# Per-head inverse RMS of the HGRN2 output, computed on GpSimd as a power with a constant exponent tile

A Trainium2 kernel in raw Bass, reviewed for correctness before it was run.

## The reference

~~~python
import jax, jax.numpy as jnp
from jax import lax
import numpy as np
D_MODEL = 1024
BATCH = 1
SEQ = 512
DEPTH = 2
N_MIXERS = 2
NORM_EPS = 1e-6
MLA_HEADS = 8
MLA_Q_LORA = 384
MLA_KV_LORA = 256
MLA_NOPE = 128
MLA_ROPE = 64
MLA_V = 128
ROPE_THETA = 10000.0
ATTN_QBLOCK = 128
HG_HEADS = 8
HG_DK = D_MODEL // HG_HEADS
HG_DV = D_MODEL // HG_HEADS
HG_CHUNK = 64
PEER_HEADS = 8
PEER_NKEYS = 128
PEER_EXPERTS = PEER_NKEYS * PEER_NKEYS
PEER_QDIM = 256
PEER_HALF = PEER_QDIM // 2
PEER_TOPK = 16
PEER_TBLOCK = 128
kernel_name = 'hybrid_mla_hgrn2_peer'
def _rmsnorm(x, g):
    xf = x.astype(jnp.float32)
    y = xf * lax.rsqrt(jnp.mean(xf * xf, axis=-1, keepdims=True) + NORM_EPS)
    return (y * g.astype(jnp.float32)).astype(x.dtype)
def _rope_tables(positions):
    inv = ROPE_THETA ** (-jnp.arange(0, MLA_ROPE, 2, dtype=jnp.float32) / MLA_ROPE)
    ang = positions.astype(jnp.float32)[..., None] * inv
    return jnp.cos(ang), jnp.sin(ang)
def _rope(x, cos, sin):
    x1, x2 = jnp.split(x.astype(jnp.float32), 2, axis=-1)
    return jnp.concatenate([x1 * cos - x2 * sin, x2 * cos + x1 * sin], axis=-1).astype(x.dtype)
def _mla(h, cos, sin, w_in, q_norm, w_q_up, kv_norm, w_kv_up, w_out):
    B, S, _ = h.shape
    z = h @ w_in
    c_q = z[..., :MLA_Q_LORA]
    c_kv = z[..., MLA_Q_LORA:MLA_Q_LORA + MLA_KV_LORA]
    k_rope = _rope(z[..., MLA_Q_LORA + MLA_KV_LORA:], cos, sin)
    q = (_rmsnorm(c_q, q_norm) @ w_q_up).reshape(B, S, MLA_HEADS, MLA_NOPE + MLA_ROPE)
    q_nope = q[..., :MLA_NOPE]
    q_rope = _rope(q[..., MLA_NOPE:], cos[:, :, None], sin[:, :, None])
    kv = (_rmsnorm(c_kv, kv_norm) @ w_kv_up).reshape(B, S, MLA_HEADS, MLA_NOPE + MLA_V)
    k_nope = kv[..., :MLA_NOPE]
    v = kv[..., MLA_NOPE:]
    scale = (MLA_NOPE + MLA_ROPE) ** -0.5
    nb = S // ATTN_QBLOCK
    qn_b = (q_nope * scale).reshape(B, nb, ATTN_QBLOCK, MLA_HEADS, MLA_NOPE).swapaxes(0, 1)
    qr_b = (q_rope * scale).reshape(B, nb, ATTN_QBLOCK, MLA_HEADS, MLA_ROPE).swapaxes(0, 1)
    starts = jnp.arange(nb, dtype=jnp.int32) * ATTN_QBLOCK
    kpos = jnp.arange(S, dtype=jnp.int32)
    def block(args):
        qn, qr, start = args
        s = (jnp.einsum('bqhd,bkhd->bhqk', qn, k_nope)
             + jnp.einsum('bqhr,bkr->bhqk', qr, k_rope)).astype(jnp.float32)
        qpos = start + jnp.arange(ATTN_QBLOCK, dtype=jnp.int32)
        mask = kpos[None, :] <= qpos[:, None]
        s = jnp.where(mask, s, -jnp.inf)
        p = jax.nn.softmax(s, axis=-1).astype(v.dtype)
        return jnp.einsum('bhqk,bkhd->bqhd', p, v)
    o = lax.map(block, (qn_b, qr_b, starts))
    o = o.swapaxes(0, 1).reshape(B, S, MLA_HEADS * MLA_V)
    return o @ w_out
def _hgrn2(h, lb, w_in, out_norm, w_out):
    B, S, _ = h.shape
    F = HG_HEADS * HG_DK
    E = HG_HEADS * HG_DV
    z = h @ w_in
    q_pre = z[..., :F]
    f_pre = z[..., F:2 * F]
    i_in = z[..., 2 * F:2 * F + E]
    g_pre = z[..., 2 * F + E:]
    f = lb + (1.0 - lb) * jax.nn.sigmoid(f_pre.astype(jnp.float32))
    log_f = jnp.log(f)
    k = 1.0 - f
    q = jax.nn.silu(q_pre.astype(jnp.float32))
    v = i_in.astype(jnp.float32)
    nc = S // HG_CHUNK
    def chunks(t, d):
        return t.reshape(B, nc, HG_CHUNK, HG_HEADS, d).transpose(1, 0, 3, 2, 4)
    causal = jnp.tril(jnp.ones((HG_CHUNK, HG_CHUNK), dtype=bool))[:, :, None]
    def step(state, inp):
        qc, kc, vc, lfc = inp
        b = jnp.cumsum(lfc, axis=2)
        o_inter = jnp.einsum('bhtd,bhde->bhte', qc * jnp.exp(b), state)
        diff = b[:, :, :, None, :] - b[:, :, None, :, :]
        decay = jnp.where(causal, jnp.exp(jnp.where(causal, diff, 0.0)), 0.0)
        a = jnp.einsum('bhtd,bhsd,bhtsd->bhts', qc, kc, decay)
        o_intra = jnp.einsum('bhts,bhse->bhte', a, vc)
        b_last = b[:, :, -1:, :]
        state = (jnp.exp(b_last[:, :, 0, :])[..., None] * state
                 + jnp.einsum('bhsd,bhse->bhde', kc * jnp.exp(b_last - b), vc))
        return state, o_inter + o_intra
    state0 = jnp.zeros((B, HG_HEADS, HG_DK, HG_DV), jnp.float32)
    _, o = lax.scan(step, state0, (chunks(q, HG_DK), chunks(k, HG_DK), chunks(v, HG_DV), chunks(log_f, HG_DK)))
    o = o.transpose(1, 0, 3, 2, 4).reshape(B, S, HG_HEADS, HG_DV)
    o = o * lax.rsqrt(jnp.mean(o * o, axis=-1, keepdims=True) + NORM_EPS)
    o = o.reshape(B, S, E) * out_norm.astype(jnp.float32) * jax.nn.silu(g_pre.astype(jnp.float32))
    return o.astype(h.dtype) @ w_out
def _peer(h, w_q, sub_keys, u, v):
    B, S, D = h.shape
    xb = h.reshape(B * S // PEER_TBLOCK, PEER_TBLOCK, D)
    def block(xt):
        q = (xt @ w_q).reshape(PEER_TBLOCK, PEER_HEADS, 2, PEER_HALF)
        s = jnp.einsum('thpd,hpnd->thpn', q, sub_keys).astype(jnp.float32)
        s1, i1 = lax.top_k(s[:, :, 0], PEER_TOPK)
        s2, i2 = lax.top_k(s[:, :, 1], PEER_TOPK)
        cand = (s1[..., :, None] + s2[..., None, :]).reshape(PEER_TBLOCK, PEER_HEADS, PEER_TOPK * PEER_TOPK)
        cidx = (i1[..., :, None] * PEER_NKEYS + i2[..., None, :]).reshape(PEER_TBLOCK, PEER_HEADS, PEER_TOPK * PEER_TOPK)
        top, pos = lax.top_k(cand, PEER_TOPK)
        eidx = jnp.take_along_axis(cidx, pos, axis=-1)
        gates = jax.nn.softmax(top, axis=-1)
        act = jax.nn.gelu(jnp.einsum('td,thkd->thk', xt, u[eidx]).astype(jnp.float32), approximate=False)
        return jnp.einsum('thk,thkd->td', (gates * act).astype(xt.dtype), v[eidx])
    return lax.map(block, xb).reshape(B, S, D)
def setup_inputs(seed: int = 0) -> dict:
    key = jax.random.key(seed)
    ks = jax.random.split(key, 20)
    n_a = (DEPTH + N_MIXERS - 1) // N_MIXERS
    n_b = DEPTH // N_MIXERS
    F = HG_HEADS * HG_DK
    E = HG_HEADS * HG_DV
    def nrm(k, shape, scale):
        return jax.random.normal(k, shape, jnp.float32) * scale
    def gain(k, shape):
        return 1.0 + 0.02 * jax.random.normal(k, shape, jnp.float32)
    return {
        'x': nrm(ks[0], (BATCH, SEQ, D_MODEL), 1.0),
        'positions': jnp.broadcast_to(jnp.arange(SEQ, dtype=jnp.int32), (BATCH, SEQ)),
        'ln_mix': gain(ks[1], (DEPTH, D_MODEL)),
        'ln_ffn': gain(ks[2], (DEPTH, D_MODEL)),
        'ln_final': gain(ks[3], (D_MODEL,)),
        'mla_w_in': nrm(ks[4], (n_a, D_MODEL, MLA_Q_LORA + MLA_KV_LORA + MLA_ROPE), D_MODEL ** -0.5),
        'mla_q_norm': gain(ks[5], (n_a, MLA_Q_LORA)),
        'mla_w_q_up': nrm(ks[6], (n_a, MLA_Q_LORA, MLA_HEADS * (MLA_NOPE + MLA_ROPE)), MLA_Q_LORA ** -0.5),
        'mla_kv_norm': gain(ks[7], (n_a, MLA_KV_LORA)),
        'mla_w_kv_up': nrm(ks[8], (n_a, MLA_KV_LORA, MLA_HEADS * (MLA_NOPE + MLA_V)), MLA_KV_LORA ** -0.5),
        'mla_w_out': nrm(ks[9], (n_a, MLA_HEADS * MLA_V, D_MODEL), (MLA_HEADS * MLA_V) ** -0.5),
        'hg_w_in': nrm(ks[10], (n_b, D_MODEL, 2 * F + 2 * E), D_MODEL ** -0.5),
        'hg_lb': nrm(ks[11], (DEPTH, F), 0.5),
        'hg_out_norm': gain(ks[12], (n_b, E)),
        'hg_w_out': nrm(ks[13], (n_b, E, D_MODEL), E ** -0.5),
        'peer_w_q': nrm(ks[14], (DEPTH, D_MODEL, PEER_HEADS * PEER_QDIM), D_MODEL ** -0.5),
        'peer_sub_keys': nrm(ks[15], (DEPTH, PEER_HEADS, 2, PEER_NKEYS, PEER_HALF), PEER_HALF ** -0.5),
        'peer_u': nrm(ks[16], (DEPTH, PEER_EXPERTS, D_MODEL), D_MODEL ** -0.5),
        'peer_v': nrm(ks[17], (DEPTH, PEER_EXPERTS, D_MODEL), (PEER_HEADS * PEER_TOPK) ** -0.5),
    }
def reference(x, positions, ln_mix, ln_ffn, ln_final, mla_w_in, mla_q_norm, mla_w_q_up, mla_kv_norm,
              mla_w_kv_up, mla_w_out, hg_w_in, hg_lb, hg_out_norm, hg_w_out, peer_w_q, peer_sub_keys,
              peer_u, peer_v):
    cos, sin = _rope_tables(positions)
    p = jax.nn.softmax(hg_lb.astype(jnp.float32), axis=0)
    lb_all = jnp.cumsum(p, axis=0) - p[0:1]
    h = x
    for i in range(DEPTH):
        j = i // N_MIXERS
        hn = _rmsnorm(h, ln_mix[i])
        if i % N_MIXERS == 0:
            h = h + _mla(hn, cos, sin, mla_w_in[j], mla_q_norm[j], mla_w_q_up[j], mla_kv_norm[j],
                         mla_w_kv_up[j], mla_w_out[j])
        else:
            h = h + _hgrn2(hn, lb_all[i], hg_w_in[j], hg_out_norm[j], hg_w_out[j])
        h = h + _peer(_rmsnorm(h, ln_ffn[i]), peer_w_q[i], peer_sub_keys[i], peer_u[i], peer_v[i])
    return _rmsnorm(h, ln_final)
_drawn_inputs = setup_inputs
def setup_inputs(seed=0):
    import zlib
    import numpy as np
    out = dict(_drawn_inputs(seed))
    spreads = {}
    factors = {'ln_mix': 3.158,
     'ln_ffn': 41.147,
     'ln_final': 9.027,
     'mla_q_norm': 8.0,
     'mla_kv_norm': 8.0,
     'hg_out_norm': 18.052}
    for name, (base, spread) in spreads.items():
        noise = np.random.default_rng([zlib.crc32(name.encode()), seed]).standard_normal(out[name].shape)
        drawn = base * np.exp(spread * noise) if base else spread * noise
        out[name] = __import__('jax').numpy.asarray(drawn.astype(out[name].dtype))
    for name, factor in factors.items():
        out[name] = (out[name] * factor).astype(out[name].dtype)
    return out
~~~

## The kernel before

This version produced NaN or inf:

~~~text
NonfiniteError: arena has 128 nonfinite elements, 100%
~~~

Parts that the change does not touch are left out, as marked.

~~~python
from contextlib import ExitStack
import numpy as np
import concourse.bass as bass
from concourse import mybir
ALU = mybir.AluOpType
ACT = mybir.ActivationFunctionType
AX = mybir.AxisListType
F32 = mybir.dt.float32
F32R = mybir.dt.float32r
BF16 = mybir.dt.bfloat16
F16 = mybir.dt.float16
I32 = mybir.dt.int32
U32 = mybir.dt.uint32
P = 128
SEQ, DM = 512, 1024
TT = SEQ // P
KC = DM // P
HEADS = 8
EPS = 1e-6
Q_LORA, KV_LORA, NOPE, ROPE = 384, 256, 128, 64
QC, VC = Q_LORA // P, KV_LORA // P
Q_TILES = HEADS + HEADS * ROPE // P
PARTNER = [lane ^ 16 for lane in range(32)]
ATT_SCALE = float(NOPE + ROPE) ** -0.5
THETA = 10000.0
NKEYS, TOPK = 128, 16
HK = HEADS * TOPK
AHEAD = 3
OUT_EARLY = [(0, 0), (0, 1), (1, 0), (1, 1), (0, 2), (0, 3)]
LEVELS = 7
STAIRS = 8 * TOPK + 8
LOWEST = -3.0e38
SMALLEST_F = 2.0 ** -63
INV_2PI = 1.0 / (2.0 * np.pi)
ROUNDER = 12582912.0
TWO_PI = [6.28125, 0.0019350051879882812]
TWO_PI.append(2.0 * np.pi - TWO_PI[0] - TWO_PI[1])
PI_BELOW = 3.1415925
RING = 4
APART = 2
AFTER_VALUES = (TT - 1, *range(TT - 1))
GF = 4
GG = NKEYS // GF
DENSE_T = TT - 1
D = DENSE_T * P
FAR = TT - 1
QUADS = D // 4
HALF_QUADS = 8
HALF_TOK = 4 * HALF_QUADS
HALVES = QUADS // HALF_QUADS
ROWS = 6
EARLY_ROWS = 4
ACTS_EARLY = 3
FIRST_GATHER = 12
FIRST_DVE_LOW = 36
ROUTES_AT = 38
FIRST_QUAD, END_QUAD = 41, 118
FAR_STEPS = NKEYS - 6
STREAM = [("z", 6), ("q_up", 5), ("k_up", 2), ("v_up", 2), ("mla_out", 8),
# ... lines 60 to 62 left out
BASE, N_TILES = {}, 0
# ... lines 64 to 66 left out
C_ID, C_ONE, C_CAUSAL, C_INV, C_SGN, C_COLS = 0, 128, 256, 512, 513, 514
G_NAMES = [("mix0", KC), ("ffn0", KC), ("mix1", KC), ("ffn1", KC), ("q", QC), ("kv", VC), ("out", KC),
           ("lb0", KC), ("lb1", KC)]
G_AT, G_COLS = {}, 0
# ... lines 71 to 73 left out
ARENA = 26304
M_SAME, M_LEVEL = SEQ, SEQ + P
M_IOTA = M_LEVEL + LEVELS * SEQ // 2
M_PAIR, M_COLS = M_IOTA + P, M_IOTA + P + 2 * TOPK
TIME = [*range(SEQ // 2), *range(SEQ - P - 1, SEQ // 2 - 1, -1), *range(SEQ - 1, SEQ - P - 1, -1)]
GATE_UNIT = 4096.0
# ... lines 80 to 120 left out
LAST_GATE = [8 * HEADS - k for k in (12, 11, 10, 8, 6, 4, 3, 2)]
# ... lines 122 to 161 left out
    def eight(name, last_tile, frees, banks=tuple(range(8))):
        for n in range(8):
            b.add((name, n), frees, last_tile if n == 7 else None, banks)
    norm(0)
    for m in range(6):
        b.add(("z", m), "dve" if m == 5 else "act", BASE["z"] + m)
        if m in (3, 5):
            b.add(("zss", m // 5), "sum")
    for m in range(Q_TILES):
        end = 3 * m + 2
        last = end % 8 == 7 or m == Q_TILES - 1
        b.add(("q_up", m), "act" if m < HEADS else "dve", BASE["q_up"] + end // 8 if last else None)
    for m in range(8):
        end = 2 * m + 1
        b.add(("k_up", m), "act", BASE["k_up"] + end // 8 if end % 8 == 7 else None)
    for n in range(8):
        b.add(("v_up", n), "act", BASE["v_up"] + VC - 1 if n == 7 else None, (3, 4, 5, 6, 7))
        if n == 1:
            for k in range(AHEAD):
                b.add(("s", k), "exp", None, (0, 1, 2, 3))
    for n in range(AHEAD, 4 * HEADS + AHEAD + 1):
        if n < 4 * HEADS:
            b.add(("s", n), "exp", None, (0, 1, 2, 3))
        if AHEAD <= n < 4 * HEADS + AHEAD:
            b.add(("pT", n - AHEAD), "act", None, (4, 5))
        if n > AHEAD and (n - AHEAD) % 4 == 0:
            b.add(("o", (n - AHEAD) // 4 - 1), "dve", None, (6, 7))
    after_heads = (0, 1, 2, 3, 4, 6, 5, 7)
    eight("mla_out", BASE["mla_out"] + 7, "dve", after_heads)
    def peer(layer):
        banks = tuple(range(8)) if layer else after_heads
        norm(2 * layer + 1, banks)
        for n in range(17):
            if n < 16:
                b.add((f"pq{layer}", n), "act", BASE[f"pq{layer}"] + n, banks)
            if n >= 1:
                b.add((f"sc{layer}", n - 1), "act", None, banks)
        for n in range(2 * DENSE_T):
            if n == 0:
                b.under[layer] = [b.last[bank] for bank in range(4)]
            b.add((f"v{layer}", n), "dve", BASE[f"v{layer}"] + NKEYS - 1 if n == 2 * DENSE_T - 1 else None,
                  (4, 5, 6, 7, 0, 1))
    peer(0)
    norm(2)
    for n in range(8):
        b.add(("hg_q", n), "act", BASE["hg_q"] + n)
    for n in range(8):
        b.add(("hg_f", n), "act", BASE["hg_f"] + n)
    eight("hg_i", BASE["hg_i"] + 7, "act", (2, 3, 6, 0, 1, 4, 5, 7))
    for what, h, p in recurrence():
        if what == "a":
            b.add(("a", h, p), "dve", None, (0, 1))
        elif what == "gate":
            if p == 0:
                b.add(("hg_g", h), "gate", BASE["hg_g"] + h, (6,))
        elif what not in ("values", "project"):
            b.add((what, h), *{"turn": ("turn", None, (4,)), "kd": ("kd", None, (4,)), "st": ("state", None, (5,)),
                               "ho": ("act", None, (7,))}[what])
    eight("hg_out", BASE["hg_out"] + 7, "dve", (0, 1, 2, 3, 6, 7, 5, 4))
    peer(1)
    return b
def model(nc, x, pos, consts, masks, gains, fgain, frows, mla_t, hg_t, pq_t, keys_t, u_t, u_rows, v_t, out):
    jobs = plan()
    ctx = ExitStack()
    with ctx:
        def sb(name, shape, dt=F32):
            return ctx.enter_context(nc.sbuf_tensor(name, shape, dt))
        sems = {}
        def sem(name):
            if name not in sems:
                sems[name] = ctx.enter_context(nc.semaphore(name))
            return sems[name]
        acts_dram = nc.dram_tensor("acts_dram", [NKEYS, P, D], F32, kind="Internal").ap()
        gates_dram = nc.dram_tensor("gates_dram", [GG, P, HALVES, GF, HALF_TOK], F32, kind="Internal").ap()
        PS = ctx.enter_context(nc.psum_tensor("PS", [P, 8, 512], F32))
        w_raw = sb("w_raw", [P, RING, 1024])
        w_hi = sb("w_hi", [P, RING, 1024], F32R)
        w_lo = sb("w_lo", [P, RING, 1024], F32R)
        x_hi = sb("x_hi", [P, KC, SEQ], F32R)
        x_lo = sb("x_lo", [P, KC, SEQ], F32R)
        resid = sb("resid", [P, TT, DM])
        const = sb("const", [P, C_COLS])
        mask_bits = sb("mask_bits", [P, M_COLS], mybir.dt.uint16)
        mask = mask_bits[:, :].bitcast(BF16)
        gain = sb("gain", [P, G_COLS])
        stat = sb("stat", [P, 16])
        arena = sb("arena", [P, ARENA])
        row_rec, row_bias, row_sum = (
            [stat[:, AHEAD * n + k:AHEAD * n + k + 1] for k in range(AHEAD)] for n in range(1, 4))
        ident = const[:, C_ID:C_ID + P]
        ones = const[:, C_ONE:C_ONE + P]
        causal = [const[:, C_CAUSAL + P * n:C_CAUSAL + P * (n + 1)] for n in range(2)]
        keep = mask[:, 0:SEQ]
        iota_pairs = mask[:, M_IOTA:M_PAIR].rearrange("p (e w) -> p e w", w=2)
        pair16 = mask[:, M_PAIR:M_COLS].rearrange("p (a w) -> p a w", w=2)
        same_place = mask[:, M_SAME:M_SAME + P]
        def f32(ap):
            return ap.bitcast(F32)
        def cut(offset, *shape):
            n = int(np.prod(shape))
            ap = arena[:, offset:offset + n]
            if len(shape) == 1:
                return ap
            names = "abcd"[:len(shape)]
            return ap.rearrange(f"p ({' '.join(names)}) -> p {' '.join(names)}", **dict(zip(names, shape)))
        zT = cut(0, 5, SEQ)
        cosT, sinT = cut(3584, SEQ), cut(4096, SEQ)
        tmp = cut(4608, 4, SEQ)
        qn, kn = cut(6656, HEADS, SEQ), cut(10752, HEADS, SEQ)
        qr, kr = cut(14848, 4, SEQ), [cut(16896, SEQ), cut(2560, SEQ)]
        vtok = cut(17408, TT, DM)
        pT = cut(21504, 2, TT, SEQ)
        prob = cut(0, AHEAD, SEQ)
        posi = tmp[:, 1, :].bitcast(I32)
        scaled = cut(22176, TT, DM)
        act_st = cut(0, RING, D)
        act_ld = cut(RING * D, RING, D)
        keysT = cut(0, 16, NKEYS)
        gate_st = cut(3072, 2, GG, GF, HALF_TOK)
        gate_ld = cut(3072, 2, HALVES, GF, HALF_TOK)
        cand = cut(3072, HEADS, STAIRS)
        hot = cut(4160, TOPK * HK // 2).bitcast(F16).rearrange("p (a n) -> p a n", a=TOPK)
        list_ids = cut(5184, 256).bitcast(F16).rearrange("p (s a h w) -> p s a h w", s=2, a=TOPK, h=HEADS)
        place = cut(5440, HK).bitcast(F16).rearrange("p (s n) -> p s n", s=2)
        scores = cut(7168, 4, TT, NKEYS)
        qT = cut(9216, 2, SEQ)
        row_id = cut(10496, HK)
        val = cut(11264, TT, 16, TOPK)
        ixu = cut(12288, TT, 16, TOPK).bitcast(U32)
        top = cut(13312, TT, HEADS, TOPK)
        halfu = cut(5568, 3, HK).bitcast(U32)
        halff = cut(5952, 3, HK)
        posu = halfu[:, 2, :]
        ids = cut(14464, 2, TT, HK)
        gsum = cut(15488, 32)
        row_at = cut(15520, HK).bitcast(U32)
        far_act, far_gelu, far_w = cut(15648, HK), cut(15776, HK), cut(15904, HK)
        routeT = cut(16032, 4 * D).bitcast(F16).rearrange("p (n t w) -> p n t w", n=4, w=2)
        onehot1 = cut(17568, 1024).bitcast(F16).rearrange("p (o t e) -> p o t e", o=2, t=8)
        same2 = cut(18592, 512).bitcast(F16).rearrange("p (t e) -> p t e", t=8)
        onehot2 = cut(19104, 2048).bitcast(F16).rearrange("p (o n t e) -> p o n t e", o=2, n=2, t=8)
        product = cut(17568, RING, D)
        far_gain = cut(17568, DM)
        far_x = cut(21152, DM)
        row = [cut(22176 + DM * n, DM) for n in range(EARLY_ROWS)]
        row += [cut(11264 + DM * n, DM) for n in range(ROWS - EARLY_ROWS)]
        gk, gq, gb, gg_, gv = (cut(4096 * n, HEADS, SEQ) for n in range(5))
        def of_halves(ap, first, second, step, count, inner, size):
            return bass.AP(ap.tensor, ap.offset + first,
                           [list(ap.ap[0]), [second - first, 2], [step, count], [inner, size]])
        def level_keys(ap, m):
            return of_halves(ap, 0, SEQ // 2 + m, 2 * m, P // m, 1, m)
        def level_queries(ap, m):
            return of_halves(ap, m, SEQ // 2, 2 * m, P // m, 1, m)
        def backward(ap):
            n = ap.shape[-1]
            return bass.AP(ap.tensor, ap.offset + n - 1, [list(ap.ap[0]), [-1, n]])
        vrec = gv.rearrange("p a b -> p (a b)").rearrange("p (t d) -> p t d", t=TT)
        R0 = 20480
        e_all, diff, xx = cut(R0, 2, SEQ), cut(R0 + 1024, 2, SEQ), cut(R0 + 2048, 2, SEQ)
        kdec, kdT = cut(R0 + 3072, SEQ), cut(R0 + 3584, TT, P)
        a_sb = cut(R0 + 4096, 2, SEQ)
        state = cut(R0 + 5120, 3, P)
        lbt = cut(26272, 4, KC)
        head_sum, rstd = (cut(25984 + 32 * n, HEADS, TT) for n in range(2))
        final_gain = cut(0, DM)
        final = cut(1024, TT, DM)
        ps_ready, tile_used = sem("ps_ready"), sem("tile_used")
        freed = {who: sem(f"{who}_freed") for who in ("act", "dve", "exp", "state", "kd", "sum", "turn", "gate")}
        hi_ready, pool_low, dve_low = sem("hi_ready"), sem("pool_low"), sem("dve_low")
        landed = [sem(f"landed{n}") for n in range(RING)]
        x_in = [sem(f"x_in{t}") for t in range(TT)]
        act_stored = [sem(f"act_stored{n}") for n in range(RING)]
        act_loaded = [sem(f"act_loaded{n}") for n in range(RING)]
        gate_stored = [sem(f"gate_stored{n}") for n in range(2)]
        gate_loaded = [sem(f"gate_loaded{n}") for n in range(2)]
        row_in = [sem(f"row_in{n}") for n in range(ROWS)]
        gelu_done = sem("gelu_done")
        gate_moved = sem("gate_moved")
        gates_made = sem("gates_made")
        onehots = sem("onehots")
        def tile_order(k):
            return AFTER_VALUES if k in (2, 4) else tuple(range(TT))
        def chunked(ap):
            return ap.rearrange("p (c t) -> p c t", t=P)
        def PSb(key):
            return PS[:, jobs.bank[key], :]
        def ready(eng, key):
            name, count = jobs.ready[key]
            eng.wait_ge(sem(name), count)
        def free(ins, key):
            return ins.then_inc(freed[jobs.frees[key][0]], 1)
        def was_freed(eng, key):
            frees, count = jobs.frees[key]
            eng.wait_ge(freed[frees], count)
        def wait_low(eng, n):
            by_pool, by_dve = lows_before(n)
            if low_by_dve(n):
                eng.wait_ge(dve_low, by_dve + 1)
            else:
                eng.wait_ge(pool_low, by_pool + 1)
        def row_landed(eng, layer, k):
            per_layer = len(range(k % ROWS, 2 * HK, ROWS))
            eng.wait_ge(row_in[k % ROWS], 16 * (per_layer * layer + k // ROWS + 1))
        def row_consumed(eng, layer, k):
            if k < HK:
                eng.wait_ge(sem("dotted"), HK * layer + k + 1)
            else:
                eng.wait_ge(sem("far_added"), HK * layer + k - HK + 1)
        def scaling(n):
            return PS[:, 2 + n % 2, :]
        def scaling_used(eng, n):
            if n >= 0 and n % 8 == 0:
                eng.wait_ge(sem("k_decayed"), n // 8 + 1)
            elif n >= 0:
                eng.wait_ge(sem("level_x"), n // 8 * LEVELS + n % 8)
        def product_at(ap, c):
            r, col = (c % RING % 2) * 4, D if c % RING < 2 else 0
            return ap[:, r:r + DENSE_T, col:col + P]
        u_at, v_at = u_rows, v_t.rearrange("l c p d -> (l c p) d")
        blocks = {
            "z": mla_t, "pq0": pq_t[0], "u0": u_t[0], "v0": v_t[0], "hg_q": hg_t, "pq1": pq_t[1],
            "u1": u_t[1], "v1": v_t[1],
        }
        block = ctx.enter_context(nc.Block())
        @block.sync
        def _(sp):
            def load_tile(n, src, slot):
                if n >= RING:
                    wait_low(sp, n - RING)
                sp.dma_start(w_raw[:, slot, :], src).then_inc(landed[slot], 16)
            def load_range(name, count, first=0):
                tiles = blocks[name]
                for k in range(first, first + count):
                    load_tile(BASE[name] + k, tiles[k], (BASE[name] + k) % RING)
            for t in range(TT):
                sp.dma_start(resid[:, t, :], x[t * P:(t + 1) * P, :]).then_inc(x_in[t], 16)
            sp.dma_start(gain[:, :], gains).then_inc(sem("gain_in"), 16)
            load_range("z", 2)
            sp.dma_start(const[:, P:C_COLS], consts[:, P:C_COLS]).then_inc(sem("const_in"), 16)
            sp.dma_start(posi, pos.partition_broadcast(P)).then_inc(sem("pos_in"), 16)
            load_range("z", 21, 2)
            sp.dma_start(mask_bits[:, :], masks).then_inc(sem("mask_in"), 16)
            def experts(layer):
                u, v = blocks[f"u{layer}"], blocks[f"v{layer}"]
                bu, bv = BASE[f"u{layer}"], BASE[f"v{layer}"]
                load_range(f"pq{layer}", RING)
                was_freed(sp, ("mla_out", 7) if layer == 0 else ("hg_out", 7))
                sp.dma_start(keysT, keys_t[layer]).then_inc(sem("keys_in"), 16)
                sp.dma_start(far_gain, frows[layer:layer + 1, :].partition_broadcast(P))\
                    .then_inc(sem("far_gain_in"), 16)
                load_range(f"pq{layer}", 16 - RING, RING)
                def store_gates(h):
                    sp.wait_ge(gate_moved, 4 + QUADS * layer + HALF_QUADS * (h + 1))
                    sp.dma_start(
                        gates_dram[:, :, h].rearrange("g p f t -> p g (f t)"),
                        gate_st[:, h % 2].rearrange("p g f t -> p g (f t)")).then_inc(gate_stored[h % 2], 16)
                def load_act(c):
                    sp.wait_ge(act_stored[c % RING], 16 * (NKEYS // RING * layer + c // RING + 1))
                    if c >= RING:
                        sp.wait_ge(sem("product_made"), NKEYS * layer + c - RING + 1)
                    sp.dma_start(act_ld[:, c % RING, :], acts_dram[c]).then_inc(act_loaded[c % RING], 16)
                def load_gates(g):
                    if g >= 2:
                        sp.wait_ge(sem("product_made"), NKEYS * layer + GF * (g - 1))
                    sp.dma_start(gate_ld[:, g % 2].rearrange("p h f t -> p (h f t)"),
                                 gates_dram[g].rearrange("p h f t -> p (h f t)")).then_inc(gate_loaded[g % 2], 16)
                stored = 0
                for s in range(2 * NKEYS + 8):
                    if s < NKEYS:
                        load_tile(bu + s, u[s], (bu + s) % RING)
                    elif s < 2 * NKEYS:
                        load_tile(bv + s - NKEYS, v[s - NKEYS], (bv + s - NKEYS) % RING)
                    if stored < HALVES and quads_before(s - 5) >= HALF_QUADS * (stored + 1):
                        store_gates(stored)
                        stored += 1
                    if s == NKEYS - 1:
                        for b in range(2):
                            sp.wait_ge(gate_stored[b], 16 * (HALVES // 2) * (layer + 1))
                        load_gates(0)
                        load_gates(1)
                    for c in range(act_loads_before(s), act_loads_before(s + 1)):
                        if c % GF == 2 and 1 <= c // GF < GG - 1:
                            load_gates(c // GF + 1)
                        load_act(c)
            experts(0)
            load_range("hg_q", 40)
            experts(1)
            sp.wait_ge(sem("final_free"), 1)
            sp.dma_start(final_gain, fgain.partition_broadcast(P)).then_inc(sem("fgain_in"), 16)
            for i, t in enumerate(tile_order(4)):
                for half in range(2):
                    w = slice(half * 512, half * 512 + 512)
                    sp.wait_ge(sem("final_made"), 2 * i + half + 1)
                    sp.dma_start(out[t * P:(t + 1) * P, w], final[:, t, w]).then_inc(sem("out_done"), 16)
            sp.wait_ge(sem("out_done"), 32 * TT)
        @block.gpsimd
        def _(pool):
            def lows(first, end):
                for n in range(first, end):
                    pool.wait_ge(hi_ready, n + 1)
                    pool.tensor_tensor(w_lo[:, n % RING, :], w_raw[:, n % RING, :], f32(w_hi[:, n % RING, :]),
                                       ALU.subtract).then_inc(pool_low, 1)
            def gather(layer, first, end):
                for k in range(first, end):
                    if k >= ROWS:
                        row_consumed(pool, layer, k - ROWS)
                    elif layer:
                        row_consumed(pool, layer - 1, 2 * HK - 1)
                    at = row_at[:, k % HK:k % HK + 1]
                    pool.indirect_dma_start(row[k % ROWS], None, u_at if k < HK else v_at,
                                            bass.IndirectOffsetOnAxis(ap=at, axis=0))\
                        .then_inc(row_in[k % ROWS], 16)
            def gathers(layer):
                bu = BASE[f"u{layer}"]
                pool.wait_ge(sem("row_at"), layer + 1)
                pool.wait_ge(sem("far_scaled"), layer + 1)
                gather(layer, 0, EARLY_ROWS)
                lows(bu + FIRST_GATHER, bu + FIRST_DVE_LOW)
                pool.wait_ge(sem("routed"), layer + 1)
                gather(layer, EARLY_ROWS, 2 * HK)
            def take_diff(n):
                h, k = divmod(n, 8)
                if n >= 2:
                    pool.wait_ge(sem("level_exp"), n - 1)
                d = diff[:, n % 2, :]
                half, b = SEQ // 2, gb[:, h, :]
                if k == 0:
                    ins = pool.tensor_tensor(of_halves(d, 0, half, P, 2, 1, P),
                                             of_halves(b, P - 1, half, P, 2, 0, P),
                                             of_halves(b, 0, half, P, 2, 1, P), ALU.subtract)
                else:
                    m = P >> k
                    ins = pool.tensor_tensor(of_halves(d, 0, half, 2 * m, P // m, 1, 2 * m),
                                             of_halves(b, 0, half, 2 * m, P // m, 1, 2 * m),
                                             of_halves(b, m - 1, half + m, 2 * m, P // m, 0, 2 * m), ALU.subtract)
                ins.then_inc(sem("level_diff"), 1)
            lows(0, BASE["u0"] + FIRST_GATHER)
            gathers(0)
            lows(BASE["hg_q"], BASE["hg_g"] + 2)
            def head_roots(h):
                pool.wait_ge(sem("head_sq"), h + 1)
                pool.tensor_tensor(rstd[:, h, :], head_sum[:, h, :], head_sum[:, 0, :], ALU.pow)\
                    .then_inc(sem("head_rstd"), 1)
            pool.wait_ge(sem("cumulated"), HEADS)
            for n in range(8 * HEADS):
                take_diff(n)
                if n % 8 == 0 and n >= 16:
                    head_roots(n // 8 - 2)
                if n in (6, 9, 11):
                    lows(BASE["hg_g"] + n // 3, BASE["hg_g"] + n // 3 + 1) if n < 11 else                         lows(BASE["hg_g"] + RING, BASE["hg_g"] + RING + 1)
                elif n >= 16 and n % 8 == 0:
                    lows(BASE["hg_g"] + RING + n // 8 - 1, BASE["hg_g"] + RING + n // 8)
            head_roots(HEADS - 2)
            head_roots(HEADS - 1)
            lows(BASE["hg_out"] + RING - 1, BASE["u1"] + FIRST_GATHER)
            gathers(1)
        @block.scalar
        def _(act):
            step = [0]
            def chain(ins):
                step[0] += 1
                ins.then_inc(sem("act_step"), 1)
                act.wait_ge(sem("act_step"), step[0])
            def high(n, slot, lap):
                act.wait_ge(landed[slot], lap * 16 + 16)
                if n >= RING:
                    act.wait_ge(tile_used, n - (RING - 1))
                act.activation(w_hi[:, slot, :], w_raw[:, slot, :], ACT.Copy).then_inc(hi_ready, 1)
            def next_high(n):
                if n + RING < N_TILES:
                    high(n + RING, n % RING, (n + RING) // RING)
            def square_of_resid(k, i):
                t = tile_order(k)[i]
                if k >= 1:
                    act.wait_ge(sem("resid_done"), TT * (k - 1) + i + 1)
                else:
                    act.wait_ge(x_in[t], 16)
                act.activation(scaled[:, t, :], resid[:, t, :], ACT.Square, accum_out=stat[:, t:t + 1])\
                   .then_inc(sem("squares"), 1)
            def root_of_mean(k, i):
                t = tile_order(k)[i]
                act.wait_ge(sem("mean"), TT * k + i + 1)
                act.activation(stat[:, 8 + t:9 + t], stat[:, 4 + t:5 + t], ACT.Sqrt).then_inc(sem("root"), 1)
            def rstd_of_resid(k):
                for i in range(TT + 1) if k == 0 else range(k in (2, 4), TT):
                    if i < TT:
                        square_of_resid(k, i)
                    if k == 0 and i >= 1:
                        root_of_mean(k, i - 1)
                    if k >= 1:
                        root_of_mean(k, i)
            def norm(k, last_tile=None):
                rstd_of_resid(k)
                if k == 0:
                    for n in range(2):
                        high(n, n, 0)
                    act.wait_ge(sem("gain_in"), 16)
                for c in range(KC):
                    g = G_AT[["mix0", "ffn0", "mix1", "ffn1"][k]] + c
                    ready(act, ("xT", k, c))
                    act.activation(x_hi[:, c, :], PSb(("xT", k, c)), ACT.Copy,
                                   scale=gain[:, g:g + 1]).then_inc(sem("x_high"), 1)
                if k >= 1:
                    for n in range(last_tile - APART + 1, last_tile + 1):
                        next_high(n)
            act.dma_start(ident, consts[:, 0:P]).then_inc(sem("ident_in"), 16)
            act.wait_ge(sem("one_made"), 1)
            act.activation(stat[:, 12:13], stat[:, 12:13], ACT.Sqrt)
            norm(0)
            for n in range(2, RING):
                high(n, n, 0)
            def sine(n):
                act.wait_ge(sem("angle"), n + 1)
                act.activation([sinT, cosT][n], tmp[:, n, :], ACT.Sin).then_inc(sem("sines"), 1)
            def latent_root(n):
                act.wait_ge(sem("latent_mean"), n + 1)
                act.activation(tmp[:, 0, :], tmp[:, 0, :], ACT.Sqrt).then_inc(sem("latent_root"), 1)
            def latent_high(m):
                act.wait_ge(sem("latent_room"), m + 1)
                act.wait_ge(sem("latent"), m + 1)
                act.activation(x_hi[:, m, :], zT[:, m, :], ACT.Copy).then_inc(sem("latent_high"), 1)
            for m in range(5):
                if m == 3:
                    latent_root(0)
                ready(act, ("z", m))
                act.activation(qn[:, m, :], PSb(("z", m)), ACT.Square).then_inc(sem("latent_sq"), 1)
                free(act.activation(zT[:, m, :], PSb(("z", m)), ACT.Copy), ("z", m))
                if m == 2:
                    sine(0)
                next_high(BASE["z"] + m)
            for m in range(QC):
                latent_high(m)
            next_high(BASE["z"] + 5)
            sine(1)
            latent_root(1)
            for m in range(Q_TILES):
                if m == 4:
                    for k in range(QC, QC + VC):
                        latent_high(k)
                if m < HEADS:
                    ready(act, ("q_up", m))
                    free(act.activation(qn[:, m, :], PSb(("q_up", m)), ACT.Copy), ("q_up", m))
                for b in range(3 * m, 3 * m + 3):
                    if b % 8 == 7:
                        next_high(BASE["q_up"] + b // 8)
            next_high(BASE["q_up"] + (3 * Q_TILES - 1) // 8)
            for m in range(8):
                ready(act, ("k_up", m))
                free(act.activation(kn[:, m, :], PSb(("k_up", m)), ACT.Copy, scale=ATT_SCALE), ("k_up", m))
                if m % 4 == 3:
                    next_high(BASE["k_up"] + m // 4)
            def value_rows(n):
                ready(act, ("v_up", n))
                free(act.activation(vtok[:, n // 2, (n % 2) * 512:(n % 2) * 512 + 512],
                                    PSb(("v_up", n)), ACT.Copy), ("v_up", n))
            def exponent(n):
                w = (n % 4 + 1) * P
                act.wait_ge(sem("bias"), n + 1)
                if n >= AHEAD:
                    ready(act, ("pT", n - AHEAD))
                k = n % AHEAD
                free(act.activation(prob[:, k, 0:w], PSb(("s", n))[:, 0:w], ACT.Exp, bias=row_bias[k],
                                    accum_out=row_sum[k]), ("s", n))
            def head_high(h):
                ready(act, ("o", h))
                act.activation(x_hi[:, h, :], PSb(("o", h)), ACT.Copy).then_inc(sem("o_high"), 1)
            value_rows(0)
            value_rows(1)
            for n in range(AHEAD):
                exponent(n)
                if n >= 1:
                    value_rows(n + 1)
            for n in range(AHEAD + 1, 8):
                value_rows(n)
            act.wait_ge(sem("bound_less_max"), 1)
            act.activation(lbt[:, 0:2, :], lbt[:, 0:2, :], ACT.Exp).then_inc(sem("bound_exp"), 1)
            for n in range(4 * HEADS):
                h, qt = n // 4, n % 4
                ready(act, ("pT", n))
                if qt == 0 and h >= 2:
                    ready(act, ("o", h - 2))
                free(act.activation(pT[:, h % 2, 0:qt + 1, qt * P:(qt + 1) * P],
                                    PSb(("pT", n))[:, 0:(qt + 1) * P].rearrange("p (j q) -> p j q", q=P),
                                    ACT.Copy), ("pT", n))
                if n + AHEAD < 4 * HEADS:
                    exponent(n + AHEAD)
                if n >= 5 and (n - 5) % 4 == 0:
                    head_high((n - 5) // 4)
            next_high(BASE["v_up"])
            next_high(BASE["v_up"] + 1)
            head_high(HEADS - 1)
            for n in range(8 - APART):
                next_high(BASE["mla_out"] + n)
            def experts(layer):
                bu, bv, bq = BASE[f"u{layer}"], BASE[f"v{layer}"], BASE[f"pq{layer}"]
                if layer == 0:
                    act.sem_inc(gelu_done, 4)
                    act.sem_inc(gate_moved, 4)
                norm(2 * layer + 1, bq - 1)
                for n in range(17):
                    if n < 16:
                        ready(act, (f"pq{layer}", n))
                        if n >= 2:
                            ready(act, (f"sc{layer}", n - 2))
                        free(act.activation(qT[:, n % 2, :], PSb((f"pq{layer}", n)), ACT.Copy),
                             (f"pq{layer}", n))
                        next_high(bq + n)
                    if n >= 1:
                        ready(act, (f"sc{layer}", n - 1))
                        if n - 1 >= 4:
# ... lines 673 to 772 left out
            def head_squares(h):
                ready(act, ("ho", h))
                for c in range(TT):
                    t = slice(c * P, (c + 1) * P)
                    ins = act.activation(gk[:, h, t], PSb(("ho", h))[:, t], ACT.Square,
                                         accum_out=head_sum[:, h, c:c + 1])
                ins.then_inc(sem("head_sq"), 1)
            def head_scaled(h):
                act.wait_ge(sem("head_rstd"), h + 1)
                for c in range(TT):
                    t = slice(c * P, (c + 1) * P)
                    ins = act.activation(gq[:, h, t], PSb(("ho", h))[:, t], ACT.Copy, scale=rstd[:, h, c:c + 1])
                free(ins, ("ho", h))
            def gated_high(h):
# ... lines 787 to 844 left out
        def _(dve):
# ... lines 846 to 852 left out
            def mean_square(k, i):
                t = tile_order(k)[i]
                dve.wait_ge(sem("squares"), TT * k + i + 1)
                dve.tensor_scalar(stat[:, 4 + t:5 + t], stat[:, t:t + 1], 1.0 / DM, EPS, ALU.mult, ALU.add)\
                   .then_inc(sem("mean"), 1)
            def reciprocal_root(k, i):
# ... lines 859 to 938 left out
            def latent_mean(n):
                ready(dve, ("zss", n))
                if n == 0:
                    dve.wait_ge(sem("sines"), 1)
                free(dve.tensor_scalar(tmp[:, 0, :], PSb(("zss", n)), 1.0 / (Q_LORA, KV_LORA)[n], EPS,
                                       ALU.mult, ALU.add), ("zss", n))
                was_freed(dve, ("zss", n))
# ... lines 946 to 1320 left out
            dve.wait_ge(sem("squares"), TT * 5)
            chain(dve.tensor_scalar(done, stat[:, 13:14], 1.0 / DM, EPS, ALU.mult, ALU.add))
            reciprocal_root(4, 2)
            scale_half(tile_order(4)[2], 0)
# ... lines 1325 to 1698 left out
def kernel(**inputs):
# ... lines 1700 to 1734 left out
    args = [nc.dram_tensor(k, v.shape, _mybir.dt.from_np(v.dtype), kind="ExternalInput").ap()
            for k, v in arrays.items()]
    args.append(nc.dram_tensor("out_0", (SEQ, DM), _mybir.dt.float32, kind="ExternalOutput").ap())
# ... lines 1738 to 1741 left out
~~~

## The change

The HGRN2 output norm needs one inverse root per head and token from the sums of squares that ScalarE leaves in `head_sum`. The change computes it entirely on GpSimd: it adds `P * EPS` to the sum, then raises the result to -0.5 with a `tensor_tensor` power against a small constant tile. That tile, `minus_half`, is filled once before the recurrence loop. ScalarE then needs no Sqrt between its exponentials, and semaphores order the Pool steps among themselves.

~~~diff
--- before.py
+++ after.py
@@ -323,8 +323,9 @@
         a_sb = cut(R0 + 4096, 2, SEQ)
         state = cut(R0 + 5120, 3, P)
         lbt = cut(26272, 4, KC)
         head_sum, rstd = (cut(25984 + 32 * n, HEADS, TT) for n in range(2))
+        minus_half = cut(26048, TT)
         final_gain = cut(0, DM)
         final = cut(1024, TT, DM)
         ps_ready, tile_used = sem("ps_ready"), sem("tile_used")
         freed = {who: sem(f"{who}_freed") for who in ("act", "dve", "exp", "state", "kd", "sum", "turn", "gate")}
@@ -500,11 +501,15 @@
             gathers(0)
             lows(BASE["hg_q"], BASE["hg_g"] + 2)
             def head_roots(h):
                 pool.wait_ge(sem("head_sq"), h + 1)
-                pool.tensor_tensor(rstd[:, h, :], head_sum[:, h, :], head_sum[:, 0, :], ALU.pow)\
-                    .then_inc(sem("head_rstd"), 1)
+                pool.tensor_scalar(rstd[:, h, :], head_sum[:, h, :], P * EPS, None, ALU.add)\
+                    .then_inc(sem("head_mean"), 1)
+                pool.wait_ge(sem("head_mean"), h + 1)
+                pool.tensor_tensor(rstd[:, h, :], rstd[:, h, :], minus_half, ALU.pow).then_inc(sem("head_rstd"), 1)
             pool.wait_ge(sem("cumulated"), HEADS)
+            pool.memset(minus_half, -0.5).then_inc(sem("exponent_made"), 1)
+            pool.wait_ge(sem("exponent_made"), 1)
             for n in range(8 * HEADS):
                 take_diff(n)
                 if n % 8 == 0 and n >= 16:
                     head_roots(n // 8 - 2)
~~~

## The check

The check is the build for the chip, then a run in the instruction-level simulator with its race detector on. The run must end, and the outputs must be finite and agree with the reference within bounds. The ways it can end:

A. it passes
B. a data race: two accesses to the same memory (SBUF, PSUM or DRAM) that nothing orders, a PSUM bank conflict among them
C. a semaphore race: a wait that different increments can meet, or an increment or clear that is not ordered with a wait and can change what the wait sees
D. deadlock or hang: instructions wait on each other for ever, whether the build finds the cycle, the simulator stops, or the run times out
E. NaN or inf turns up in an output or on the way
F. wrong values: finite, but they differ from the reference by more than the check allows
G. a read of memory that was never written or still holds another tile's data, or an access out of bounds
H. the build refuses the kernel: no space, an operand or instruction that the hardware rules do not allow, or a check of the builder such as low-precision accumulation
I. the chip stops the program with an error

## The review, before the run

**Old failure.** The old exponent was `head_sum[:, 0, :]`, so head 0 computed s to the power s. That leaves fp32 range once s passes about 27, and sums over 128 squared outputs are far larger. The 128 bad elements match one `scale=rstd[:, h, c:c+1]` operand. The new base is at least 1.28e-4, so the power is at most about 88 and always finite.

**Arena placement.**
- `head_sum` is 25984..26016, `rstd` is 26016..26048 and `minus_half` is 26048..26052.
- `state` ends at 25984 and `lbt` starts at 26272, so nothing listed for the recurrence overlaps the new tile.
- Two tensors of other phases do overlap it: `scaled` tile 3 and `row[3]`, both 25248..26272.

**Ordering before the memset.** It follows `pool.wait_ge(sem("cumulated"), HEADS)`. The cumulated gates depend on the `hg_f` matmuls. Those follow the transposes that read `scaled` on the same PE queue. Layer 0's last gather, k = 255, lands in `row[3]`. Its consumption precedes the residual that norm 2 squares into `scaled`. The old contents are therefore dead and ordered.

**Ordering after the last power.** ScalarE waits `head_rstd` up to 8 in `head_scaled` before the output projection can finish. Norm 3 overwrites `scaled` only after `resid_done`. Layer 1 gathers wait `far_scaled` at 2. Both follow the last read of `minus_half`.

**Same-engine hazards.** The Trainium skill's GPSIMD page says consecutive Pool instructions are no barrier between its cores. Here every dependent pair has a completion wait: `exponent_made` at 1 after the memset, and `head_mean` at h+1 between add and power. The in-place power reads and writes the same four columns.

**Counts.** `head_roots` runs for h = 0..5 at n = 16, 24, ..., 56, then for 6 and 7, in ascending order. `head_mean` and `head_rstd` each rise by one per call. The visible code increments `head_mean` only here. `head_rstd` moves to the second instruction, so ScalarE cannot see the intermediate sum.

**Deadlock.** The added waits are on Pool's own earlier instructions, so they add no cycle across engines. The wait on `head_sq` keeps its position. The old run apparently reached the read of head 0's `rstd`, so that position works for h = 0. Later heads repeat it, and the last two come after all diffs are issued. The tail, where gates and `lows` interleave, was not exercised and the ScalarE order is not shown, which leaves a small risk.

**Build rules.** The `tensor_tensor` power on Pool was already accepted, because the old version ran. All operands are SBUF fp32 `[P, 4]` starting at partition 0. The new forms are a Pool memset and a one-operation `tensor_scalar` with an immediate and `None`. Both look ordinary.

**Uninitialised reads.** Every column of `head_sum[:, h, :]` is written by the four `accum_out` activations before the `head_sq` increment. All of `minus_half` is set by the memset.

**Numerics, the least trusted place.** The reference needs (s/128 + eps)^-0.5, which equals sqrt(128) · (s + 128·eps)^-0.5. The Pool code supplies only the second factor, and `head_scaled` uses it unmodified. A factor of 11.31 must sit elsewhere, most naturally in the host-prepared `out` gain, which is not shown. If it is missing, the HGRN2 branch is 11 times too small and the check fails. Writing `P * EPS` in a single-operation `tensor_scalar` suggests the fold exists: the instruction could have applied 1/P and EPS together at no extra instruction, as `mean_square` does. The mean form is not needed if the gain carries the root.

Chances: A 74%, B 2%, C 1%, D 4%, E 2%, F 12%, G 1%, H 4%, I 0%.

Forecast: A

## The result

The version passed the check.

## Why

The fault of the earlier version decides most of this. It ran `pool.tensor_tensor(rstd[:, h, :], head_sum[:, h, :], head_sum[:, 0, :], ALU.pow)`, so the exponent was head 0's own sum. For head 0 that is s to the power s, which passes the fp32 limit near s = 27, and these are sums over 128 squares. The message "arena has 128 nonfinite elements, 100%" has the size of one `[P, 1]` operand such as `scale=rstd[:, h, c:c+1]`. That match is an inference. The new version changed only this path and its exponent tile, and it passes, so the fault lay in that path.

**Exponent tile.** `minus_half = cut(26048, TT)` holds columns 26048 to 26051. `rstd` ends at 26048 and `lbt` begins at 26272. The range also lies in token tile 3 of `scaled` and in `row[3]`, both 25248 to 26272, so the time of the fill matters as much as its place. The memset follows `pool.wait_ge(sem("cumulated"), HEADS)`, after norm 2 has finished with `scaled`. Filled at the head of the Pool program, it would have been overwritten by the norms and the layer 0 gathers, and the power would have used their data as its exponent (not run). An offset of 26016 would have laid it on head 0's `rstd` (not run).

**End of its life.** Norm 3 writes `scaled` again only after `resid_done`. That needs the output projection, which needs every head scaled behind `act.wait_ge(sem("head_rstd"), h + 1)`. Layer 1's early gathers wait for `far_scaled` at 2. Both come after the last power.

**Steps of one head.** The add increments `head_mean`, Pool waits for h + 1, and only the power increments `head_rstd`. `head_roots` runs at n = 16, 24, 32, 40, 48 and 56 for heads 0 to 5, then for 6 and 7, so call h brings each semaphore to h + 1. Had the `head_rstd` increment stayed on the first instruction, ScalarE could have scaled by s + 128·eps (not run).

**Waits.** The two new waits are met by Pool instructions that stand just before them. The wait for `head_sq` did not move. No new wait between engines arises.

**Numbers.** With `P * EPS` added, the base is at least 1.28e-4, so the result is at most about 88. The reference wants (s/128 + eps)^-0.5, which is sqrt(128) times what Pool produces. `head_scaled` applies `rstd` as it stands, so the factor of about 11.3 has to be restored elsewhere. Since the outputs agree with the reference, it is. If it were missing, the HGRN2 branch would be about 11 times too small.

The evidence does not settle where that factor sits; the `"out"` gain columns are the natural place. Nor does it show how close the result is to the allowed bounds, or which single access raised the earlier error.

## On a chip

The pass leaves open whether GpSimd's power with a negative fractional exponent is supported and as accurate on a chip as in the simulator, and whether the extra Pool instructions cost time; nothing shown covers either. The orderings tied to completion semaphores rest on the code.

## The review in hindsight

The forecast was right. The deciding step was to write (s/128 + eps)^-0.5 as sqrt(128) · (s + 128·eps)^-0.5. It then judged, from the deliberate `P * EPS` in a `tensor_scalar` with a free second operation, that the factor is restored in a gain. It was marked as the least trusted place and given 12% for wrong values, which suits a factor whose home is in lines left out. The pass confirms that the factor is restored, though not where.

One argument is looser than it looks. Under "Same-engine hazards" the review leans on the rule that "consecutive Pool instructions are no barrier between its cores". That rule concerns an instruction that reads partitions another core wrote. The memset, the add and the power all work on the same partitions, so no core reads what another core wrote. The waits `exponent_made` and `head_mean` are still sound as explicit same-engine ordering, and nothing shown says that they may be dropped, but the quoted rule does not show that they are needed. Whether the race detector would have objected without them is not run.

The arena intervals and the call counts were worked out with numbers and hold.

## What to carry to other kernels

When a constant tile is cut from a shared arena, check its columns, the time of its fill and the time of its last read against every tensor of other phases over the same columns. When one instruction becomes two, check that the semaphore the consumer waits for has moved to the last of them. When a mean is replaced by a sum with a scaled epsilon, write out the factor that is left over and look for the place that restores it. Read the exponent of a power as carefully as its base: the earlier version took it from data and produced non-finite values.
